# A change to a kernel

A Trainium2 kernel in raw Bass. Each change is traced through the code before it is run; then its result is given, and at the end why.

## The inputs

From the reference program:

~~~python
D_MODEL = 1024
BATCH = 1
SEQ = 1024
DEPTH = 1
DEC_BATCH = 8
DEC_SEQ = 8
PAST_LEN = 4096
PAGE_SIZE = 128
NSA_HEADS = 8
NSA_KV_HEADS = 2
NSA_HD = 64
CMP_BLOCK = 32
CMP_STRIDE = 16
SEL_BLOCK = 64
SEL_TOPN = 8
WINDOW = 512
Q_BLOCK = 128
FORCED_BONUS = 1e4
GDN_HEADS = 4
GDN_HD = 128
GDN_CONV = 4
GDN_CHUNK = 64
MEM_TOKENS = 256
XA_HEADS = 4
XA_HD = D_MODEL // XA_HEADS
D_FF = 2816
FFN_CONV = 3
ROPE_THETA = 10000.0
EPS = 1e-6
NEG = -1e30
NSA_Q_W = NSA_HEADS * NSA_HD
NSA_KV_W = 3 * 2 * NSA_KV_HEADS * NSA_HD
NSA_GATE_W = 3 * NSA_HEADS
GDN_W = GDN_HEADS * GDN_HD
MIX_W = NSA_Q_W + GDN_W
XA_W = XA_HEADS * XA_HD
IN_SPLITS = (NSA_Q_W, NSA_KV_W, NSA_GATE_W, 3 * GDN_W, GDN_W, GDN_HEADS, GDN_HEADS)
IN_COLS = NSA_Q_W + NSA_KV_W + NSA_GATE_W + 4 * GDN_W + 2 * GDN_HEADS
kernel_name = 'hymba_nsa_gdn_convffn_step'
~~~

The reference program's inputs, by name, type and shape:

~~~text
x_prompt: float32 [1, 1024, 1024]
x_sample: float32 [8, 8, 1024]
mem_prompt: float32 [1, 256, 1024]
cache_nsa_kv: float32 [1, 320, 128, 4, 2, 64]
cache_nsa_win: float32 [1, 8, 512, 2, 2, 64]
state_gdn: float32 [1, 8, 4, 128, 128]
cache_gdn_conv: float32 [1, 8, 3, 1536]
cache_ffn_conv: float32 [1, 8, 2, 5632]
cache_mem_kv: float32 [1, 8, 256, 2, 4, 256]
page_table: int32 [8, 32]
attn_norm_w: float32 [1, 1024]
w_in: float32 [1, 1024, 3360]
nsa_q_norm_w: float32 [1, 64]
nsa_k_norm_w: float32 [1, 3, 64]
cmp_pe: float32 [1, 2, 32, 64]
cmp_w: float32 [1, 2, 32, 64, 64]
gdn_conv_w: float32 [1, 4, 1536]
gdn_a_log: float32 [1, 4]
gdn_dt_bias: float32 [1, 4]
gdn_norm_w: float32 [1, 128]
w_out: float32 [1, 1024, 1024]
mem_norm_w: float32 [1, 1024]
w_xk: float32 [1, 1024, 1024]
w_xv: float32 [1, 1024, 1024]
xk_norm_w: float32 [1, 256]
xattn_norm_w: float32 [1, 1024]
w_xq: float32 [1, 1024, 1024]
xq_norm_w: float32 [1, 256]
w_xo: float32 [1, 1024, 1024]
ffn_norm_w: float32 [1, 1024]
w_up: float32 [1, 1024, 5632]
ffn_conv_w: float32 [1, 3, 5632]
ffn_conv_b: float32 [1, 5632]
w_down: float32 [1, 2816, 1024]
~~~

## The kernel

This version passes the check below. Parts that the changes do not touch are left out, as marked.

~~~python
from contextlib import ExitStack
import concourse.bass as bass
from concourse import mybir
F32 = mybir.dt.float32
I32 = mybir.dt.int32
ALU = mybir.AluOpType
ACT = mybir.ActivationFunctionType
AX = mybir.AxisListType.X
ds = bass.ds
P = 128
D = 1024
KD = D // P
SEQ = 1024
NB, NT = 8, 8
SAMP = NB * NT
TOK = SEQ + SAMP
NTILE = 9
# ... lines 18 to 35 left out
WIN = 512
# ... lines 37 to 39 left out
class Stage:
    def __init__(self, nc, name):
        self.nc, self.name, self.ctx, self.sems = nc, name, ExitStack(), []
    def sb(self, name, shape, dt=F32):
        return self.ctx.enter_context(self.nc.sbuf_tensor(f"{self.name}_{name}", shape, dt))
    def ps(self, name, shape=(P, 512), dt=F32):
        return self.ctx.enter_context(self.nc.psum_tensor(f"{self.name}_{name}", list(shape), dt))
    def sem(self, name):
        s = self.nc.alloc_semaphore(f"{self.name}_{name}")
        self.sems.append(s)
        return s
# ... lines 51 to 64 left out
def stage_delta(nc, io, scr, gT, cum, gates, ident, half, keys):
    H, N = 4, 7
    SAMPLE, PAIRS = 8, 4
    LO, HI = slice(0, 64), slice(64, P)
    with Stage(nc, "delta") as st:
# ... lines 70 to 76 left out
        vx = st.sb("vx", [SAMP, 2, NB, P])
        bsel = st.sb("bsel", [SAMP, NB])
# ... lines 79 to 183 left out
        def cols(t):
            return slice(t * P, (t + 1) * P)
# ... lines 186 to 197 left out
        def hd(h):
            return slice(h * P, (h + 1) * P)
# ... lines 200 to 205 left out
        def heads_of(b, r=slice(0, P)):
            return b[r, :].rearrange("p (h n) -> p h n", h=H)
        with nc.Block() as block:
            @block.sync
            def _(sp):
# ... lines 211 to 219 left out
                for b in range(NB):
                    sp.dma_start(io["win_s"][b, 0:WIN - NT, :], io["cache_win"][b, NT:WIN, :]).then_inc(keys.copied, 16)
                    sp.dma_start(io["win_s"][b, WIN - NT:WIN, :], io["wrows"][SEQ + b * NT:SEQ + (b + 1) * NT, :]).then_inc(keys.copied, 16)
# ... lines 223 to 228 left out
                for t in range(2 * PAIRS):
# ... lines 230 to 234 left out
                    if t == 3:
                        sp.wait_ge(state_out, 64)
                        for n in range(4):
                            r, two = slice(2 * n * P, 2 * (n + 1) * P), slice(2 * n, 2 * n + 2)
                            sp.dma_start(keys.rows()[:, two, :], io["rows"][r, 0:384].rearrange("(t p) n -> p t n", p=P)).then_inc(keys.rows_here[n], 16)
                            sp.dma_start(keys.win_keys()[:, two, :], io["wrows"][r, 0:P].rearrange("(t p) n -> p t n", p=P)).then_inc(keys.rows_here[n], 16)
# ... lines 241 to 246 left out
            def _(pe):
# ... lines 248 to 256 left out
                def decay_rows(t):
                    mask = cum[:, 1 if t == SAMPLE else 0, :]
                    per_head(ring("gc", t), lambda h: gates[:, t, 28 + h:29 + h].to_broadcast([P, P]), lambda h: mask).then_inc(ring_done, 1)
# ... lines 260 to 344 left out
                def sample_states(h0):
# ... lines 346 to 349 left out
                    for h in range(h0, h0 + 2):
                        for b in range(NB):
                            t = slice(b * NT, (b + 1) * NT)
# ... lines 353 to 382 left out
                pe.matmul(tiles(w_bank[:, 0:32]), cum[:, 0, :], gates[:, 0:8, 28:32], start=True, stop=True)
                pe.matmul(w_bank[:, 32:36], cum[:, 1, :], gates[:, 8, 28:32], start=True, stop=True)
                pe.matmul(tiles(w_bank[:, 36:68]), whole, gates[:, 0:8, 28:32], start=True, stop=True)
                pe.matmul(w_bank[:, 68:72], cum[:, 2, :], gates[:, 8, 28:32], start=True, stop=True).then_inc(sums_done, 1)
# ... lines 387 to 631 left out
            def _(dve):
# ... lines 633 to 649 left out
                def matrix(t):
                    r = ring_of("kk", t)
                    dve.wait_ge(dec_ready, nth_front(t) + 1)
                    for h in range(H):
                        dve.scalar_tensor_tensor(bm_of(t)[:, h, :], r[:, hd(h)], gates[:, t, 24 + h:25 + h], bm_of(t)[:, h, :], ALU.mult, ALU.mult)
# ... lines 655 to 663 left out
                def values_out(t):
                    r, s = heads_of(ring_of("vt", t)), slot(t)
                    release(dve.tensor_tensor(vb[s][:, :, :], r, col(gates[:, t, 24:28]), ALU.mult))
# ... lines 667 to 709 left out
                def sample_values():
                    dve.wait_ge(back_turned, 1)
                    dve.wait_ge(u_ready[1], 1)
                    dve.tensor_tensor(vn[0:SAMP, :, :], u[1][0:SAMP, :, :], heads_of(w_bank, slice(0, SAMP)), ALU.subtract).then_inc(svn_ready, 1)
                def sample_outputs():
                    dve.wait_ge(sout_done, 1)
                    dve.wait_ge(oin_ready, 1)
                    dve.tensor_tensor(o_in[:, :, :], o_in[:, :, :], heads_of(w_bank, slice(0, SAMP)), ALU.add).then_inc(o_summed, 1)
                def spread(h):
                    dve.tensor_tensor(vx[:, h % 2, :, :], vn[0:SAMP, h, :].unsqueeze(1).to_broadcast([SAMP, NB, P]),
                                      bsel[:, :].unsqueeze(2).to_broadcast([SAMP, NB, P]), ALU.mult).then_inc(vx_ready, 1)
# ... lines 721 to 743 left out
                dve.tensor_tensor(ex[:, 0, :].rearrange("p (t h) -> p t h", h=H), ex[:, 0, :].rearrange("p (t h) -> p t h", h=H), gates[:, :, 24:28], ALU.mult)
# ... lines 745 to 829 left out
def stage_front(nc, io, scr, gT, cum, gates, ident, half):
    SEGS = [(0, 512), (512, 1024), (1024, 1312), (1312, 1824)]
    NORMED = 8
    with Stage(nc, "front") as st:
# ... lines 834 to 842 left out
        conv_buf = st.sb("conv_buf", [P, GCH, NB, 3])
# ... lines 844 to 851 left out
        xs = st.sb("xs", [P, NB, NT + 3])
# ... lines 853 to 871 left out
        cleared = st.sem("cleared")
# ... lines 873 to 900 left out
        with nc.Block() as block:
            @block.sync
            def _(sp):
                rows, wrows = io["rows"], io["wrows"]
# ... lines 905 to 919 left out
                def store(i):
                    row = slice(i * P, (i + 1) * P)
                    sp.wait_ge(nat_kept, 4 * i + 4)
                    sp.wait_ge(rows_ready, i + 1)
                    for out, src in [(scr["qc"][row, :], normed[:, 0:8, :]), (scr["qr"][row, :], rot[:, 0:8, :]),
                                     (rows[row, 0:128], normed[:, 8:10, :]), (rows[row, 256:384], rot[:, 10:12, :]),
                                     (wrows[row, 0:128], rot[:, 12:14, :])]:
                        sp.dma_start(out, src.rearrange("p a b -> p (a b)")).then_inc(stored, 16)
                    for out, src in [(rows[row, 128:256], nat[:, 640:768]), (rows[row, 384:512], nat[:, 896:1024]),
                                     (wrows[row, 128:256], nat[:, 1152:1280]), (scr["z"][row, :], z[:, :]),
                                     (scr["misc"][row, :], gates[:, i, :])]:
# ... lines 931 to 951 left out
            def _(pe):
                pe.wait_ge(cleared, 1)
# ... lines 954 to 1004 left out
            def _(act):
                act.wait_ge(cleared, 1)
# ... lines 1007 to 1031 left out
                def tile(i):
# ... lines 1033 to 1045 left out
                    act.activation(gates[:, i, 0:28], wide[:, 2, 256:284], ACT.Sigmoid, scale=scale)
# ... lines 1047 to 1068 left out
            def _(dve):
# ... lines 1070 to 1076 left out
                dve.sem_inc(cleared, 1)
# ... lines 1078 to 1115 left out
                def heads(i):
# ... lines 1117 to 1145 left out
                    dve.tensor_tensor(gates[:, i, 28:32], y[:, :], a_log[:, :], ALU.mult).then_inc(rows_ready, 1)
# ... lines 1147 to 1160 left out
class Keys:
    def __init__(self, nc, ctx):
# ... lines 1163 to 1165 left out
        self.rows_here = [nc.alloc_semaphore(f"keys_rows_here{n}") for n in range(4)]
        self.copied = nc.alloc_semaphore("keys_copied")
    def states(self):
        return self.room[:, :].rearrange("p (h b n) -> p h b n", h=4, b=NB)
    def rows(self):
# ... lines 1171 to 1173 left out
def stage_channels_and_delta(nc, io, scr, ident, half, ctx):
    with ExitStack() as own:
        gT = own.enter_context(nc.sbuf_tensor("gT", [P, GCH, TOKP], F32))
        cum = own.enter_context(nc.sbuf_tensor("cum", [P, 3, P], F32))
        gates = own.enter_context(nc.sbuf_tensor("gates", [P, NTILE, 32], F32))
        stage_front(nc, io, scr, gT, cum, gates, ident, half)
        keys = Keys(nc, ctx)
        stage_delta(nc, io, scr, gT, cum, gates, ident, half, keys)
    return keys
def stage_prompt_keys(nc, io, scr, ident, half, keys, kbias, vbias, ks, kw, kc, vs, vw, vc, ahead, queries):
    NK, NC = SEQ // P, 66
    wblk = keys.wblk
    with Stage(nc, "pk") as st:
        pe_in = st.sb("pe_in", [P, 2, 32])
        rows, wk, here = keys.rows(), keys.win_keys(), keys.rows_here
# ... lines 1189 to 1208 left out
        with nc.Block() as block:
            @block.sync
            def _(sp):
# ... lines 1212 to 1215 left out
                for k in range(2):
                    queries.load(sp, scr, k)
                    queries.load_flags(sp, io, k)
                    queries.load_gates(sp, scr, k)
                sp.dma_start(queries.wmask[:, :], io["win_mask"]).then_inc(queries.const_here, 16)
                load_mem_weights(sp, io, ahead, 0)
                sp.dma_start(vs[:, :, :], io["rows"][0:SEQ, 384:512].rearrange("(t p) n -> p t n", p=P)).then_inc(v_here, 16)
                sp.dma_start(vw[:, 4:, :], io["wrows"][0:SEQ, 128:256].rearrange("(t p) n -> p t n", p=P)).then_inc(v_here, 16)
# ... lines 1224 to 1231 left out
            def _(pe):
                for t in range(NK):
# ... lines 1234 to 1237 left out
                    for n in range(3):
                        pe.transpose(turned[s][:, n * P:(n + 1) * P], rows[:, t, n * P:(n + 1) * P], ident[:, :])
# ... lines 1240 to 1286 left out
def stage_nsa_prompt_attend(nc, io, scr, ident, half, ks, kw, kc, vs, vw, vc, ahead, queries):
# ... lines 1288 to 1328 left out
    with Stage(nc, "pa") as st:
        qz, gates, bonus, ok, wmask = queries.qz, queries.gates, queries.bonus, queries.ok, queries.wmask
        q_here, ok_here, gates_here, const_here = queries.here, queries.ok_here, queries.gates_here, queries.const_here
# ... lines 1332 to 1364 left out
        cleared = st.sem("cleared")
# ... lines 1366 to 1387 left out
        with nc.Block() as block:
            @block.sync
            def _(sp):
                def load(k):
# ... lines 1392 to 1397 left out
                    queries.load_gates(sp, scr, k)
# ... lines 1399 to 1432 left out
            def _(pe):
# ... lines 1434 to 1448 left out
                def turn_q(k):
                    pe.wait_ge(q_here[k % 2], 64 * (k // 2 + 1))
                    for n in range(2):
                        out = turn(front_turn(k, n))
                        for g in range(4):
                            t = pe.transpose(out[:, g * P:(g + 1) * P], qz[:, k % 2, n, g, :, :].rearrange("p a b -> p (a b)"), ident[:, :])
# ... lines 1455 to 1466 left out
                def cmp_scores(k):
                    out = slot(front_chunk(k))
                    pe.wait_ge(t_ready, front_turn(k, 1) + 1)
                    for g in range(4):
                        for kv in range(2):
                            d = slice(HD * kv, HD * (kv + 1))
                            m = pe.matmul(out[:, kv, g * 64:(g + 1) * 64], qT[d, k % 2, 0, g, :], kc[d, :], start=True, stop=True)
                    m.then_inc(qk_done, 1)
                def scores(v, c):
# ... lines 1476 to 1479 left out
                    for (kind, g2, part, lo, n), at in pieces(k)[c]:
                        for kv in range(2):
                            d = slice(HD * kv, HD * (kv + 1))
# ... lines 1483 to 1498 left out
                def use_cmp(u):
# ... lines 1500 to 1504 left out
                    for kv in range(2):
                        d = slice(HD * kv, HD * (kv + 1))
                        pe.matmul(po[d, 0:256], vc[:, d], pcT[:, k % 3, 4 * kv + 2 * gp:4 * kv + 2 * gp + 2, :].rearrange("p a b -> p (a b)"),
                                  start=True, stop=False, skip_group_check=True)
                def use_block(u, i):
# ... lines 1510 to 1513 left out
                    for kv in range(2):
                        d = slice(HD * kv, HD * (kv + 1))
# ... lines 1516 to 1647 left out
            def _(pool):
# ... lines 1649 to 1687 left out
                pool.wait_ge(cleared, 1)
# ... lines 1689 to 1706 left out
            def _(dve):
# ... lines 1708 to 1724 left out
                def cmp_probs(k):
# ... lines 1726 to 1736 left out
                    dve.wait_ge(gates_here[k % 3], 16 * (k // 3 + 1))
                    if k:
                        dve.wait_ge(t_done, front_turn(k - 1, 3) + 1)
                    dve.tensor_tensor(sg[:, :, :], sc[:, :, :], gates[:, k % 3, 0:24:3].unsqueeze(2).to_broadcast([P, 8, 64]), ALU.mult).then_inc(sg_ready, 1)
# ... lines 1741 to 1780 left out
                def weigh(v):
# ... lines 1782 to 1789 left out
                    for kv in range(2):
                        h = 4 * kv + 2 * gp
                        m = dve.tensor_tensor(sums[:, v % 3, 2 * kv:2 * kv + 2, :], sums[:, v % 3, 2 * kv:2 * kv + 2, :],
                                              gates[:, k % 3, 3 * h:3 * h + 6].rearrange("p (g c) -> p g c", c=3)[:, :, 1:3], ALU.mult)
# ... lines 1794 to 1801 left out
                dve.sem_inc(cleared, 1)
# ... lines 1803 to 1847 left out
class Ahead:
    MAIN = [(0, 0), (0, 1), (0, 2), (1, 0), (1, 1)]
    def __init__(self, nc, ctx):
        self.pages = ctx.enter_context(nc.sbuf_tensor("ahead_pages", [1, NB * NPAGE], I32))
# ... lines 1852 to 1870 left out
class Queries:
    def __init__(self, nc, ctx):
        def sb(name, shape):
            return ctx.enter_context(nc.sbuf_tensor(f"queries_{name}", shape, F32))
        self.qz = sb("qz", [P, 2, 2, 4, 2, HD])
        self.gates = sb("gates", [P, 3, 32])
# ... lines 1877 to 1879 left out
        self.here = [nc.alloc_semaphore(f"queries_here{n}") for n in range(2)]
        self.ok_here = [nc.alloc_semaphore(f"queries_ok_here{n}") for n in range(2)]
        self.gates_here = [nc.alloc_semaphore(f"queries_gates_here{n}") for n in range(3)]
        self.const_here = nc.alloc_semaphore("queries_const_here")
    def load(self, sp, scr, k):
        for n, name in enumerate(("qc", "qr")):
            for kv in range(2):
                src = scr[name][k * P:(k + 1) * P, 256 * kv:256 * (kv + 1)].rearrange("p (g d) -> p g d", d=HD)
                sp.dma_start(self.qz[:, k % 2, n, :, kv, :], src).then_inc(self.here[k % 2], 16)
# ... lines 1889 to 1891 left out
    def load_gates(self, sp, scr, k):
        sp.dma_start(self.gates[:, k % 3, :], scr["misc"][k * P:(k + 1) * P, :]).then_inc(self.gates_here[k % 3], 16)
def stage_nsa_prompt(nc, io, scr, ident, half, kbias, vbias, keys, front, ahead):
    with ExitStack() as ctx:
        def sb(name, shape):
            return ctx.enter_context(nc.sbuf_tensor(name, shape, F32))
# ... lines 1898 to 1903 left out
def stage_nsa(nc, io, scr, ident, half, keys, front, after):
    ahead = Ahead(nc, after)
    with ExitStack() as ctx:
        def sb(name, shape):
            return ctx.enter_context(nc.sbuf_tensor(name, shape, F32))
# ... lines 1909 to 1912 left out
def stage_nsa_sample_attend(nc, io, scr, ident, kbias, vbias, ahead, keys):
    NS, R, BP = 8, 3, NB // 2
    STEPS = BP * NS
    CARRY = 129
    with Stage(nc, "ns") as st:
        last = st.sb("last", [P, 4, 512])
        cT = st.sb("cT", [P, 2, 16, 2, CARRY])
        wab = st.sb("wab", [P, 2, 16, 2, HD])
        kcmp = st.sb("kcmp", [P, 2, 256])
        vT = st.sb("vT", [P, 2, 256])
        vcmp = st.sb("vcmp", [P, 2, 2, P])
        vs2 = st.sb("vs2", [P, 2, 3, NPAGE // 2, P])
        ssel = st.sb("ssel", [P, 3, PAST // 2])
        snew = st.sb("snew", [P, 2, NT])
        win_v = st.sb("win_v", [P, 2, 4, P])
        new_k = st.sb("new_k", [NT, 2, 2, P])
        new_v = st.sb("new_v", [NT, 2, 2, P])
        kwT = st.sb("kwT", [P, 2, WIN])
        knT = st.sb("knT", [P, 2, 2 * NT])
        qz = st.sb("qz", [P, 2, P])
        qT = st.sb("qT", [P, 2, 2, P])
        gates = st.sb("gates", [P, 4, 3])
        gsum = st.sb("gsum", [P, P])
        bonus = st.sb("bonus", [P, 65])
        newb = st.sb("newb", [P, NT])
        winb = st.sb("winb", [P, WIN + NT])
        pc = st.sb("pc", [P, 256])
        swin = st.sb("swin", [P, 2, WIN + NT])
        pp = st.sb("pp", [P, 264])
        imp = st.sb("imp", [P, 65])
        top = st.sb("top", [P, 8])
        rep = st.sb("rep", [P, 65])
        mx = st.sb("mx", [P, 8])
        sums = st.sb("sums", [P, 2, 3])
        parts = st.sb("parts", [P, 5])
        pT = st.sb("pT", [P, 2, 512])
        o = st.sb("o", [P, HD])
        sc = [st.ps(f"sc{k}") for k in range(2)]
        pt = [st.ps(f"pt{k}") for k in range(2)]
        cc = [st.ps(f"cc{k}") for k in range(2)]
        mi = st.ps("mi")
# ... lines 1954 to 1959 stand in the diff
        wv_here = st.sem("wv_here")
        wab_here = st.sem("wab_here")
        here = [[st.sem(f"here{b2}{r}") for r in range(R)] for b2 in range(2)]
        c_kept = [st.sem(f"c_kept{b2}") for b2 in range(2)]
        v_kept = [st.sem(f"v_kept{b2}") for b2 in range(2)]
        sc_done = st.sem("sc_done")
        sc_kept = st.sem("sc_kept")
        kw_done = st.sem("kw_done")
        q_ready = st.sem("q_ready")
        ns_done = st.sem("ns_done")
        nk_kept = st.sem("nk_kept")
        cc_done = st.sem("cc_done")
        kc_kept = st.sem("kc_kept")
        vc_kept = st.sem("vc_kept")
        cs_done = st.sem("cs_done")
        v_turned = st.sem("v_turned")
        v_ready = st.sem("v_ready")
        carg_ready = st.sem("carg_ready")
        cexp_done = st.sem("cexp_done")
        p_ready = st.sem("p_ready")
        imp_done = st.sem("imp_done")
        imp_kept = st.sem("imp_kept")
        warg_ready = st.sem("warg_ready")
        wexp_done = st.sem("wexp_done")
        arg_ready = st.sem("arg_ready")
        exp_done = st.sem("exp_done")
        r_done = st.sem("r_done")
        r_ready = [st.sem(f"r_ready{k}") for k in range(2)]
        pv_done = st.sem("pv_done")
        o_ready = st.sem("o_ready")
        o_out = st.sem("o_out")
        ROUNDS = [("c", 0, 2)] + [("s", 4 * s, 4) for s in range(NS)] + [("n", 0, 2), ("w", 0, 4)]
        NR = len(ROUNDS)
        PLAN = {3: range(0, 4), 4: range(4, 7), 5: range(7, NR)}
        ITEMS = NS + 1
        ROWS = [slice(64 * b2, 64 * b2 + 64) for b2 in range(2)]
        def page_ring(b2, g):
            return last if (b2, g % R) == (1, 2) else ahead.ring(b2, g % R)
        def pages_of(b2, g):
            if (b2, g) in ahead.MAIN:
                return ahead.first_here[b2, g], 64
            return here[b2][g % R], 64 * (g // R + (0 if (b2, g % R) in ahead.MAIN else 1))
        def scored(g):
            return ITEMS * (g // NS) + g % NS + 2
        def third(bp, s):
# ... lines 2005 to 2010 stand in the diff
                def load_q(bp):
                    for b2 in range(2):
                        for kv in range(2):
                            r = slice(64 * b2 + 32 * kv, 64 * b2 + 32 * kv + 32)
# ... lines 2015 to 2025 stand in the diff
                        sp.dma_start(new_v[:, b2, 0, :], io["rows"][tokens(bp, b2), 384:512]).then_inc(wv_here, 16)
                        sp.dma_start(new_v[:, b2, 1, :], io["wrows"][tokens(bp, b2), P:2 * P]).then_inc(wv_here, 16)
                def load_pages(g):
                    if g >= R:
                        sp.wait_ge(c_kept[0], g - R + 1)
                        sp.wait_ge(v_kept[0], g - R + 1)
                        sp.wait_ge(sc_done, scored(g - R))
                    for k in range(4):
                        at = 2 * (g // NS) * NPAGE + 4 * (g % NS) + k
                        page = sp.value_load(ahead.pages[0:1, at:at + 1], min_val=0, max_val=POOL - 1)
                        sp.dma_start(page_ring(0, g)[:, k, :], io["cache_kv"][ds(page, 1), :, :].rearrange("a i n -> (a i) n")).then_inc(here[0][g % R], 16)
                def store_o(bp):
                    sp.wait_ge(o_ready, bp + 1)
                    for b2 in range(2):
# ... lines 2040 to 2048 stand in the diff
                        load_pages(g)
                    if s == 5 and bp < BP - 1:
# ... lines 2051 to 2057 stand in the diff
                            sp.wait_ge(pv_done, NR * bp)
                        load_window_values(bp)
                for b2 in range(2):
                    sp.wait_ge(c_kept[b2], STEPS)
                    sp.wait_ge(v_kept[b2], STEPS)
                sp.wait_ge(sc_done, scored(STEPS - 1))
                for n in range(2):
                    sp.dma_start(ahead.out_weights(n), io["w_out"].rearrange("(k p) n -> p k n", p=P)[:, 4 * n:4 * n + 4, :]).then_inc(ahead.wo_here[n], 16)
                store_o(BP - 1)
                sp.wait_ge(o_out, 64 * BP)
                sp.wait_ge(keys.copied, 256)
            @block.gpsimd
            def _(pool):
                def load_pages(g):
                    if g >= R:
                        pool.wait_ge(c_kept[1], g - R + 1)
                        pool.wait_ge(v_kept[1], g - R + 1)
                        pool.wait_ge(sc_done, scored(g - R))
                    for k in range(4):
                        at = (2 * (g // NS) + 1) * NPAGE + 4 * (g % NS) + k
                        page = pool.value_load(ahead.pages[0:1, at:at + 1], min_val=0, max_val=POOL - 1)
                        pool.dma_start(page_ring(1, g)[:, k, :], io["cache_kv"][ds(page, 1), :, :].rearrange("a i n -> (a i) n")).then_inc(here[1][g % R], 16)
                load_pages(R - 1)
                for g in range(STEPS):
                    if 1 <= g <= STEPS - R:
                        load_pages(g + R - 1)
                    bp, s = g // NS, g % NS
                    for b2 in range(2):
                        pool.wait_ge(*pages_of(b2, g))
                        if bp and s >= 4:
                            pool.wait_ge(pv_done, NR * (bp - 1) + s - 2)
                        elif bp > 1:
                            pool.wait_ge(pv_done, NR * (bp - 2) + s + 6)
# ... lines 2091 to 2103 stand in the diff
                    if bp:
                        act.wait_ge(ns_done, bp)
                    act.activation(knT[:, :, :].rearrange("p a b -> p (a b)"), mi[:, 256:256 + 4 * NT], ACT.Copy).then_inc(q_ready, 1)
                def keep(g):
                    bp, s = g // NS, g % NS
                    for b2 in range(2):
                        act.wait_ge(*pages_of(b2, g))
                        if s % 4 == 0 and g:
                            act.wait_ge(cc_done, 2 * bp + s // 4)
                        if s == 4:
                            act.activation(cT[:, :, :, b2, 0:1].rearrange("p c e n -> p (c e n)"),
                                           cT[:, :, :, b2, CARRY - 1:CARRY].rearrange("p c e n -> p (c e n)"), ACT.Copy)
                        at = 1 + 32 * (s % 4)
                        act.activation(cT[:, :, :, b2, at:at + 32].rearrange("p c e (k n) -> p (c e) k n", k=4),
                                       page_ring(b2, g)[:, :, 0:256].rearrange("p k (a n) -> p a k n", n=8), ACT.Copy).then_inc(c_kept[b2], 1)
                def cmp_exp(bp):
                    act.wait_ge(carg_ready, bp + 1)
                    act.activation(pc[:, 0:255], mi[:, 0:255], ACT.Exp, bias=mx[:, 0:1], accum_out=sums[:, bp % 2, 0:1]).then_inc(cexp_done, 1)
                def win_exp(bp):
                    act.wait_ge(warg_ready, bp + 1)
                    act.activation(swin[:, bp % 2, :], swin[:, bp % 2, :], ACT.Exp, bias=mx[:, 2:3], accum_out=sums[:, bp % 2, 2:3]).then_inc(wexp_done, 1)
                def exps(bp):
                    act.wait_ge(arg_ready, bp + 1)
                    for k in range(4):
                        part = ssel[:, third(bp, 2 * k), 1024 * (k % 2):1024 * (k % 2 + 1)]
                        act.activation(part, part, ACT.Exp, bias=mx[:, 1:2], accum_out=parts[:, k:k + 1]).then_inc(exp_done, 1)
                    part = snew[:, bp % 2, :]
                    act.activation(part, part, ACT.Exp, bias=mx[:, 1:2], accum_out=parts[:, 4:5]).then_inc(exp_done, 1)
                def take(bp, r):
                    act.wait_ge(r_done, bp * NR + r + 1)
                    if r >= 2:
                        act.wait_ge(pv_done, bp * NR + r - 1)
                    if ROUNDS[r][0] == "n":
                        act.activation(pT[0:NT, 1, 0:2 * P], pt[1][0:NT, 0:2 * P], ACT.Copy).then_inc(r_ready[1], 1)
                    else:
                        act.activation(pT[:, 1, :], pt[1][:, :], ACT.Copy).then_inc(r_ready[1], 1)
                def attend(bp, s):
                    for r in PLAN[s]:
                        if r % 2:
                            take(bp, r)
                window(0)
                for bp in range(BP):
                    g = NS * bp
                    for s in range(NS):
                        keep(g + s)
                        if s == 0 and bp:
# ... lines 2150 to 2155 stand in the diff
                            attend(bp - 1, s)
                        if s == 6 and bp < BP - 1:
                            window(bp + 1)
                cmp_exp(BP - 1)
                exps(BP - 1)
                for s in PLAN:
                    attend(BP - 1, s)
            @block.tensor
            def _(pe):
                pe.wait_ge(cleared, 1)
                def window(bp):
                    pe.wait_ge(q_here, 128 * (bp + 1))
                    pe.wait_ge(wk_here, 96 * (bp + 1))
                    if bp > 1:
                        pe.wait_ge(imp_kept, bp - 1)
                    for n in range(2):
                        pe.transpose(mi[:, n * P:(n + 1) * P], qz[:, n, :], ident[:, :])
                    for b2 in range(2):
                        for k in range(2):
                            at = 256 + (2 * b2 + k) * NT
                            t = pe.transpose(mi[:, at:at + NT], new_k[:, b2, k, :], ident[0:NT, 0:NT])
                    t.then_inc(kw_done, 1)
                def window_scores(bp):
                    pe.wait_ge(q_ready, bp + 1)
                    if bp:
                        pe.wait_ge(sc_kept, ITEMS * bp - 1)
                    out = sc[ITEMS * bp % 2]
                    for b2 in range(2):
                        m = pe.matmul(out[ROWS[b2], :], qT[:, bp % 2, 1, ROWS[b2]], kwT[:, b2, :], start=True, stop=True)
                    m.then_inc(sc_done, 1)
                    for b2 in range(2):
                        m = pe.matmul(mi[ROWS[b2], 0:2 * NT], qT[:, bp % 2, 1, ROWS[b2]], knT[:, b2, :], start=True, stop=True)
                    m.then_inc(ns_done, 1)
                def scores(g):
                    bp, s = g // NS, g % NS
# ... lines 2191 to 2234 left out
                def attend(bp, step):
# ... lines 2236 to 2247 left out
                    def use(r):
                        what, at, k = ROUNDS[r]
                        pe.wait_ge(r_ready[r % 2], bp * ((NR + 1 - r % 2) // 2) + r // 2 + 1)
                        for x in range(k):
                            for b2 in range(2):
                                rows = ROWS[b2]
                                p = pT[:, r % 2, x * P + 64 * b2:x * P + 64 * b2 + 64]
                                if what == "c":
                                    mm = pe.matmul(ac[rows, 0:P], p, vcmp[:, b2, x, :], start=(x == 0), stop=(x == 1))
                                elif what == "s":
                                    mm = pe.matmul(ac[rows, P:2 * P], p, vs2[:, b2, third(bp, at // 4), (at + x) % 16, :], start=(r == 1 and x == 0), stop=False, skip_group_check=True)
                                elif what == "w":
                                    mm = pe.matmul(ac[rows, 2 * P:3 * P], p, win_v[:, b2, x, :], start=(x == 0), stop=False, skip_group_check=True)
                                elif x == 0:
                                    mm = pe.matmul(ac[rows, P:2 * P], p[0:NT, :], new_v[:, b2, 0, :], start=False, stop=True, skip_group_check=True)
# ... lines 2263 to 2271 left out
                        for b2 in range(2):
                            pe.wait_ge(v_kept[b2], NS * bp + NS)
                        pe.wait_ge(wv_here, 96 * (bp + 1))
                        if bp:
                            pe.wait_ge(o_ready, bp)
                        turn(0)
                    for r in PLAN[step]:
                        if r + 1 < NR:
                            if r >= 1:
                                pe.wait_ge(r_ready[(r + 1) % 2], bp * ((NR + 1 - (r + 1) % 2) // 2) + (r + 1) // 2)
                            if ROUNDS[r + 1][0] in "sn":
                                pe.wait_ge(exp_done, bp * 5 + r // 2 + 1)
                            turn(r + 1)
                        use(r)
                window(0)
                for bp in range(BP):
                    g = NS * bp
                    window_scores(bp)
                    for s in range(NS):
                        scores(g + s)
                        if s == 0 and bp:
                            cmp_scores(bp - 1)
                            turn_values(bp - 1)
                        if s == 1 and bp:
                            importance(bp - 1)
                        if s == 3:
                            compress(bp, 0)
                        if s in PLAN and bp:
                            attend(bp - 1, s)
                        if s == 6 and bp < BP - 1:
                            window(bp + 1)
                    compress(bp, 1)
                cmp_scores(BP - 1)
                turn_values(BP - 1)
                importance(BP - 1)
                for s in PLAN:
# ... lines 2308 to 2314 stand in the diff
                dve.memset(vcmp[:, :, :, :], 0.0)
                dve.memset(imp[:, :], 0.0)
                dve.memset(cT[:, :, :, :, 0:1].rearrange("p c e b n -> p (c e b n)"), 0.0)
# ... lines 2318 to 2324 stand in the diff
                    dve.wait_ge(sc_done, item + 1)
                    dve.tensor_copy(ssel[:, third(bp, s), 512 * (s % 4):512 * (s % 4 + 1)], sc[item % 2][:, :]).then_inc(sc_kept, 1)
                def keep_compressed(bp, h):
                    lo = 1 - h
                    at = 127 * h
                    n = 127 + h
                    dve.wait_ge(cc_done, 2 * bp + h + 1)
                    for kv, out in enumerate(cc):
                        d, half = ROWS[kv], ROWS[1 - kv]
                        made = out[:, 0:256].rearrange("p (b n) -> p b n", b=2)[:, :, lo:lo + n]
                        dve.tensor_scalar(kcmp[d, :, at:at + n], made[d], kbias[d, 0:1], None, ALU.add).then_inc(kc_kept, 1)
                        dve.tensor_copy(vT[half, :, at:at + n], made[half]).then_inc(vc_kept, 1)
                def cmp_max(bp):
                    dve.wait_ge(cs_done, bp + 1)
                    dve.tensor_reduce(mx[:, 0:1], mi[:, 0:255], AX, ALU.max)
                    dve.drain()
                    dve.tensor_scalar(mx[:, 0:1], mx[:, 0:1], -1.0, None, ALU.mult).then_inc(carg_ready, 1)
                def keep_values(bp):
                    dve.wait_ge(v_turned, bp + 1)
                    turned = pt[0][:, :].rearrange("p (b x n) -> p b x n", b=2, x=2)
                    for kv in range(2):
                        d, half = ROWS[kv], ROWS[1 - kv]
                        dve.tensor_tensor(vcmp[:, :, 0, d], turned[:, :, 0, half], vbias[:, d].unsqueeze(1).to_broadcast([P, 2, HD]), ALU.add)
                        dve.tensor_tensor(vcmp[0:127, :, 1, d], turned[0:127, :, 1, half], vbias[0:127, d].unsqueeze(1).to_broadcast([127, 2, HD]), ALU.add)
                    dve.drain()
                    dve.sem_inc(v_ready, 1)
                def cmp_probs(bp):
                    dve.wait_ge(cexp_done, bp + 1)
                    s0 = sums[:, bp % 2, 0:1]
                    dve.tensor_scalar(s0, s0, 1e-30, None, ALU.max)
                    dve.drain()
                    dve.reciprocal(s0, s0)
                    dve.drain()
                    dve.tensor_scalar(pc[:, 0:255], pc[:, 0:255], s0, None, ALU.mult).then_inc(p_ready, 1)
                def keep_window(bp):
# ... lines 2360 to 2379 left out
                        dve.tensor_tensor(imp[:, 0:64], imp[:, 0:64], at(k), ALU.add)
                    dve.drain()
                    dve.tensor_tensor(rep[:, :], imp[:, :], bonus[:, :], ALU.add)
                    dve.drain()
                    dve.max(top[:, :], rep[:, :])
                    dve.drain()
                    dve.match_replace(rep[:, :], top[:, :], rep[:, :], 3 * NEG)
                    dve.drain()
                    dve.tensor_scalar(rep[:, :], rep[:, :], 3 * NEG, NEG, ALU.not_equal, ALU.mult)
                    dve.drain()
                def mask(bp, q):
                    s3 = ssel[:, third(bp, 4 * q), :].rearrange("p (s n) -> p s n", n=64)
                    dve.tensor_tensor_reduce(s3, s3, rep[:, 32 * q:32 * q + 32].unsqueeze(2).to_broadcast([P, 32, 64]), 1.0, NEG, ALU.add, ALU.max,
                                             mx[:, 4 + q:5 + q])
                def sel_max(bp):
                    dve.tensor_reduce(mx[:, 6:7], snew[:, bp % 2, :], AX, ALU.max)
                    dve.drain()
                    dve.tensor_reduce(mx[:, 1:2], mx[:, 4:7], AX, ALU.max)
                    dve.drain()
                    dve.tensor_scalar(mx[:, 1:2], mx[:, 1:2], -1.0, None, ALU.mult).then_inc(arg_ready, 1)
                def take(bp, s):
                    for r in PLAN[s]:
                        if r % 2 == 0:
                            dve.wait_ge(r_done, bp * NR + r + 1)
                            if r >= 2:
                                dve.wait_ge(pv_done, bp * NR + r - 1)
                            n = ROUNDS[r][2] * P
                            dve.tensor_copy(pT[:, 0, 0:n], pt[0][:, 0:n]).then_inc(r_ready[0], 1)
                def finish(bp):
                    dve.wait_ge(exp_done, bp * 5 + 5)
                    dve.wait_ge(wexp_done, bp + 1)
                    s2 = sums[:, bp % 2, 1:3]
                    dve.tensor_reduce(sums[:, bp % 2, 1:2], parts[:, :], AX, ALU.add)
                    dve.drain()
                    dve.tensor_scalar(s2, s2, 1e-30, None, ALU.max)
# ... lines 2415 to 2420 stand in the diff
                    if bp:
                        dve.wait_ge(o_out, 64 * bp)
                    for k in range(3):
                        for q in range(4):
                            r = slice(32 * q, 32 * q + 32)
                            src = ac[r, k * P + HD * (q % 2):k * P + HD * (q % 2) + HD]
                            if k == 0:
                                dve.tensor_scalar(o[r, :], src, gates[r, bp, 0:1], None, ALU.mult)
                            else:
                                dve.scalar_tensor_tensor(o[r, :], src, sums[r, bp % 2, k:k + 1], o[r, :], ALU.mult, ALU.add)
                        dve.drain()
                    dve.sem_inc(o_ready, 1)
                for bp in range(BP):
                    g = NS * bp
                    keep_window(bp)
                    for s in range(NS):
                        keep_scores(g + s)
                        if s == 0 and bp:
                            cmp_max(bp - 1)
                            keep_values(bp - 1)
                            cmp_probs(bp - 1)
                        if s == 1 and bp:
                            choose(bp - 1)
                            mask(bp - 1, 0)
                        if s == 2 and bp:
                            mask(bp - 1, 1)
                            sel_max(bp - 1)
                        if s == 3:
                            keep_compressed(bp, 0)
                        if s in PLAN and bp:
                            take(bp - 1, s)
                            if s == 5:
                                finish(bp - 1)
                    keep_compressed(bp, 1)
                cmp_max(BP - 1)
# ... lines 2456 to 2464 left out
def stage_trunk(nc, io, scr, ident, half, ahead):
# ... lines 2466 to 2468 left out
    with Stage(nc, "tr") as st:
# ... lines 2470 to 2492 left out
        w2, t2, kT, v, rows = [early[:, e - n:e] for n, e in zip(sizes, ends)]
# ... lines 2494 to 2501 left out
        buf = w3[:, 7088:7792].rearrange("p (c b k) -> p c b k", b=NB, k=2)
        y = [small[:, n * TOK:(n + 1) * TOK] for n in range(2)]
        xp = [small[:, 2176 + 1026 * n:3202 + 1026 * n] for n in range(2)]
        xs = [small[:, 4228 + 80 * n:4308 + 80 * n].rearrange("p (b t) -> p b t", b=NB) for n in range(2)]
# ... lines 2506 to 2523 left out
        p_s = rows[:, 0:MEM]
        pT_s = rows[:, MEM:2 * MEM].rearrange("p (c n) -> p c n", c=2)
# ... lines 2526 to 2535 left out
        cleared = st.sem("cleared")
# ... lines 2537 to 2602 left out
        with nc.Block() as block:
# ... lines 2604 to 2735 left out
            def _(pe):
# ... lines 2737 to 2769 left out
                def turn_stats(i):
                    pe.wait_ge(st_kept, 3 * i + 3)
                    for t in range(9):
# ... lines 2773 to 2775 left out
                        mm = pe.transpose(m[1][0:n, (t % 4) * P:(t % 4 + 1) * P], rows[:, t * P:t * P + n], ident[:, :])
# ... lines 2777 to 2826 left out
                def sample_values(g):
# ... lines 2828 to 2837 left out
                    for n in range(2):
                        for c in range(2):
                            for b in range(4):
                                r = slice(32 * b, 32 * b + 32)
# ... lines 2842 to 2966 left out
            def _(act):
# ... lines 2968 to 2985 left out
                def keep_stats(i, g):
                    a, b = GROUPS[g][1:]
                    act.wait_ge(st_done, 3 * i + g + 1)
                    act.activation(rows[:, a:b], m[0][:, 0:b - a], ACT.Copy).then_inc(st_kept, 1)
# ... lines 2990 to 3061 left out
            def _(dve):
# ... lines 3063 to 3066 left out
                dve.sem_inc(cleared, 1)
# ... lines 3068 to 3205 left out
                tok = lambda x: x.rearrange("p (b t) -> p b t", t=NT)
                with dve.Fori(0, FT) as fi:
                    for n in range(2):
# ... lines 3209 to 3214 left out
                        dve.tensor_tensor(xs[n][:, :, 2:], tok(acc[n][:, 2, SEQ - 2 * PART:LAST]), tok(rbc[:, SEQ:TOK]), ALU.mult)
# ... lines 3216 to 3219 left out
                        yp, ys = y[n][:, 0:SEQ], tok(y[n][:, SEQ:])
# ... lines 3221 to 3258 left out
        front, after = ExitStack(), ctx.enter_context(ExitStack())
# ... lines 3260 to 3262 left out
OUTS = {
    "yT": (D, TOKP), "rows": (TOKP, 512), "wrows": (TOKP, 256), "gstate_p": (4, P, P), "gstate_s": (NB, 4, P, P),
    "gconvT": (3 * GW, 27), "fconvT": (2 * FF, 18), "mem_kv": (MEM, 2048), "win_s": (NB, WIN, 256),
}
SCRATCH = {
    "qc": (TOKP, 512), "qr": (TOKP, 512), "z": (TOKP, 512), "misc": (TOKP, 32), "mix": (TOKP, 1024), "mixT": (4, P, TOKP),
    "fs": (SAMP, XH), "h1T": (D, TOK), "h2T": (D, TOK),
}
def kernel(**inputs):
# ... lines 3272 to 3284 left out
    a["cache_winT"] = g["cache_nsa_win"].reshape(NB, WIN, 2, P)[:, :, 0].transpose(0, 2, 1)
    a["cache_win"] = g["cache_nsa_win"].reshape(NB, WIN, 256)
    a["state_gdn"] = g["state_gdn"].reshape(NB, 4, P, P)
    a["gconv_bufT"] = g["cache_gdn_conv"].reshape(NB * 3, 3 * GW).T
    a["fconv_bufT"] = g["cache_ffn_conv"].reshape(NB * 2, 2 * FF).T
    cm = g["cache_mem_kv"].reshape(NB, MEM, 2, D)
    a["cache_memT"] = cm[:, :, 0].transpose(0, 2, 1)
    a["cache_memV"] = cm[:, :, 1]
    a["pages"] = g["page_table"].reshape(1, NB * NPAGE)
# ... lines 3294 to 3312 left out
    io = {k: nc.dram_tensor(f"in_{k}", v.shape, mybir.dt.from_np(v.dtype), kind="ExternalInput").ap()
          for k, v in arrays.items()}
    for k, shape in OUTS.items():
        io[k] = nc.dram_tensor(f"out_{k}", shape, F32, kind="ExternalOutput").ap()
    scr = {k: nc.dram_tensor(f"scr_{k}", shape, F32, kind="Internal").ap() for k, shape in SCRATCH.items()}
# ... lines 3318 to 3324 left out
    return (
        c(y[:SEQ]).reshape(1, SEQ, D), c(y[SEQ:TOK]).reshape(NB, NT, D),
        c(o["rows"][:SEQ]).reshape(1, 1, SEQ, 4, 2, HD), c(o["wrows"][SEQ - WIN:SEQ]).reshape(1, 1, WIN, 2, 2, HD),
        c(o["gstate_p"]).reshape(1, 1, 4, P, P), c(gconv[:3]).reshape(1, 1, 3, 3 * GW),
        c(fconv[:2]).reshape(1, 1, 2, 2 * FF), c(o["mem_kv"]).reshape(1, 1, MEM, 2, XH, XD),
        c(o["rows"][SEQ:TOK]).reshape(1, NB, NT, 4, 2, HD), c(o["win_s"]).reshape(1, NB, WIN, 2, 2, HD),
        c(o["gstate_s"]).reshape(1, NB, 4, P, P), c(gconv[3:]).reshape(1, NB, 3, 3 * GW),
        c(fconv[2:]).reshape(1, NB, 2, 2 * FF),
    )
def shape_constants():
# ... lines 3335 to 3337 left out
    pos = np.concatenate([np.arange(SEQ), np.tile(PAST + np.arange(NT), NB), np.zeros(TOKP - TOK)]).astype(f32)
# ... lines 3339 to 3350 left out
    out["bsel"] = (np.arange(SAMP)[:, None] // NT == np.arange(NB)[None, :]).astype(f32)
# ... lines 3352 to 3367 left out
~~~

## The check

Each version is built for the chip and then run in the instruction-level simulator with its race detector on. The run must end, and the outputs must be finite and agree with the reference within bounds. A version can fail by a data race, a semaphore race, a deadlock, NaN or inf, wrong values, a read of memory that it has not written, or a refusal by the build. The simulator fills memory that was never written with NaN and refuses most reads of bytes that still belong to an earlier tile.

## Change 1, to the kernel above

~~~diff
--- before.py
+++ after.py
@@ -1954,6 +1954,7 @@
         ac = st.ps("ac")
         const_here = st.sem("const_here")
         cleared = st.sem("cleared")
+        q_cleared = st.sem("q_cleared")
         q_here = st.sem("q_here")
         gates_here = st.sem("gates_here")
         wk_here = st.sem("wk_here")
@@ -2005,6 +2006,11 @@
             return (2 * bp + s // 4) % 3
         def tokens(bp, b2):
             return slice(SEQ + (2 * bp + b2) * NT, SEQ + (2 * bp + b2 + 1) * NT)
+        def load_window_keys(sp, bp):
+            for b2 in range(2):
+                sp.dma_start(kwT[:, b2, :], io["cache_winT"][2 * bp + b2, :, :]).then_inc(wk_here, 16)
+                sp.dma_start(new_k[:, b2, 0, :], io["wrows"][tokens(bp, b2), 0:P]).then_inc(wk_here, 16)
+                sp.dma_start(new_k[:, b2, 1, :], io["rows"][tokens(bp, b2), 256:384]).then_inc(wk_here, 16)
         with nc.Block() as block:
             @block.sync
             def _(sp):
@@ -2015,11 +2021,6 @@
                             for n, name in enumerate(("qc", "qr")):
                                 src = scr[name][tokens(bp, b2), 256 * kv:256 * (kv + 1)].rearrange("t (g d) -> g t d", g=4)
                                 sp.dma_start(qz[r, n, HD * kv:HD * (kv + 1)], src).then_inc(q_here, 16)
-                def load_window_keys(bp):
-                    for b2 in range(2):
-                        sp.dma_start(kwT[:, b2, :], io["cache_winT"][2 * bp + b2, :, :]).then_inc(wk_here, 16)
-                        sp.dma_start(new_k[:, b2, 0, :], io["wrows"][tokens(bp, b2), 0:P]).then_inc(wk_here, 16)
-                        sp.dma_start(new_k[:, b2, 1, :], io["rows"][tokens(bp, b2), 256:384]).then_inc(wk_here, 16)
                 def load_window_values(bp):
                     for b2 in range(2):
                         sp.dma_start(win_v[:, b2, :, :], io["cache_win"][2 * bp + b2, :, P:2 * P].rearrange("(t p) n -> p t n", p=P)).then_inc(wv_here, 16)
@@ -2040,9 +2041,8 @@
                         for kv in range(2):
                             r = slice(64 * b2 + 32 * kv, 64 * b2 + 32 * kv + 32)
                             sp.dma_start(scr["mix"][tokens(bp, b2), 0:512].rearrange("t (g k d) -> k g t d", g=4, k=2)[kv], o[r, :]).then_inc(o_out, 16)
-                sp.wait_ge(cleared, 1)
+                sp.wait_ge(q_cleared, 1)
                 load_q(0)
-                load_window_keys(0)
                 for g in range(1, STEPS):
                     bp, s = g // NS, g % NS
                     if g >= R:
@@ -2051,7 +2051,7 @@
                         sp.wait_ge(q_ready, bp + 1)
                         load_q(bp + 1)
                         sp.wait_ge(ns_done, bp + 1)
-                        load_window_keys(bp + 1)
+                        load_window_keys(sp, bp + 1)
                     if s == 7:
                         if bp:
                             store_o(bp - 1)
@@ -2091,13 +2091,17 @@
                         pool.tensor_copy(vs2[:, b2, third(bp, s), 4 * (s % 4):4 * (s % 4) + 4, :], page_ring(b2, g)[:, :, 384:512]).then_inc(v_kept[b2], 1)
             @block.scalar
             def _(act):
+                load_window_keys(act, 0)
                 for dst, name in ((newb, "samp_new"), (winb, "samp_win"), (gsum, "gsum"), (bonus, "samp_bonus")):
                     act.dma_start(dst[:, :], io[name]).then_inc(const_here, 16)
+                act.wait_ge(q_here, 128)
+                act.wait_ge(wk_here, 96)
                 act.dma_start(wab[:, :, :, :, :], io["cmp_wab"]).then_inc(wab_here, 16)
-                for b in range(NB):
-                    tok = slice(SEQ + b * NT, SEQ + (b + 1) * NT)
-                    r = slice(64 * (b % 2), 64 * (b % 2) + 64)
-                    act.dma_start(gates[r, b // 2, :], scr["misc"][tok, 0:24].rearrange("t (h c) -> h t c", c=3)).then_inc(gates_here, 16)
+                def load_gates():
+                    for b in range(NB):
+                        tok = slice(SEQ + b * NT, SEQ + (b + 1) * NT)
+                        r = slice(64 * (b % 2), 64 * (b % 2) + 64)
+                        act.dma_start(gates[r, b // 2, :], scr["misc"][tok, 0:24].rearrange("t (h c) -> h t c", c=3)).then_inc(gates_here, 16)
                 def window(bp):
                     act.wait_ge(kw_done, bp + 1)
                     act.activation(qT[:, bp % 2, :, :].rearrange("p a b -> p (a b)"), mi[:, 0:256], ACT.Copy, scale=HD ** -0.5)
@@ -2150,6 +2154,8 @@
                             cmp_exp(bp - 1)
                         if s == 1:
                             win_exp(bp)
+                            if bp == 0:
+                                load_gates()
                         if s == 3 and bp:
                             exps(bp - 1)
                         if s in PLAN and bp:
@@ -2308,7 +2314,7 @@
                     attend(BP - 1, s)
             @block.vector
             def _(dve):
-                dve.memset(qz[:, :, :], 0.0)
+                dve.memset(qz[:, :, :], 0.0).then_inc(q_cleared, 1)
                 dve.memset(pp[:, :], 0.0)
                 dve.memset(pc[:, :], 0.0)
                 dve.memset(kcmp[:, :, :], 0.0)
@@ -2318,7 +2324,6 @@
                 dve.drain()
                 dve.sem_inc(cleared, 1)
                 dve.wait_ge(const_here, 64)
-                dve.wait_ge(gates_here, 128)
                 def keep_scores(g):
                     bp, s = g // NS, g % NS
                     item = ITEMS * bp + s + 1
@@ -2415,6 +2420,7 @@
                     dve.drain()
                     dve.reciprocal(s2, s2)
                     dve.drain()
+                    dve.wait_ge(gates_here, 128)
                     dve.tensor_tensor(s2, s2, gates[:, bp, 1:3], ALU.mult)
                     dve.drain()
                     dve.wait_ge(pv_done, bp * NR + NR)
~~~

### Trace

1. The hunks, in order.
 - Stage "ns" gets one more semaphore, `q_cleared`.
 - `load_window_keys` moves out of the sync block and takes the issuing engine. It writes `kwT` and `new_k` and increments `wk_here` (six DMAs, 96).
 - The old sync-local definition goes.
 - SP waits `q_cleared` instead of `cleared` before `load_q(0)`, and no longer loads the first window keys.
 - SP passes itself for `bp + 1`.
 - ACT issues `load_window_keys(act, 0)` first, then four constants, then waits `q_here` 128 and `wk_here` 96, then loads `wab`. The gates loads become `load_gates()`.
 - `load_gates()` is called after `win_exp(0)`.
 - The `qz` memset increments `q_cleared`.
 - DVE's wait `gates_here` 128 leaves the prologue and enters `finish`.

2. `q_cleared`. The writer is `dve.memset(qz[:, :, :], 0.0).then_inc(q_cleared, 1)`. The increment sits on the engine instruction itself; the Trainium skill's PSUM page says engine-attached updates fire on completion. SP then passes `sp.wait_ge(q_cleared, 1)` and overwrites parts of `qz`, so memset and DMA are ordered. There is one increment and one waiter, and the final value is 1.

3. Does PE still see the zero halves of `qz`? `window(0)` transposes whole `qz[:, n, :]`. PE passes `pe.wait_ge(cleared, 1)`, which follows all memsets and a `dve.drain()`, and then `q_here` 128. `load_q(0)` issues 2 x 2 x 2 = 8 DMAs, or 128. Both kinds of bytes are ordered before the read.

4. What else did SP's old wait on `cleared` protect? The memsets cover `qz, pp, pc, kcmp, vcmp, imp, cT`. SP's DMA destinations are `qz`, `kwT`, `new_k`, `new_v`, `win_v`, page rings, out-weight space and DRAM. Of the cleared buffers only `qz` is an SP destination, and it is closed by step 2. SP's later page loads go to `page_ring`, not to any cleared tensor.

5. First window keys on ACT. `kwT` [P,2,512] and `new_k` [8,2,2,P] have no other first writer, and no memset touches them. Could the destination still be in use from an earlier stage? The two new DMA targets come from the same stage allocation as `newb`, `winb`, `gsum` and `bonus`, which ACT also fills at block entry, and as `qz`, which DVE writes at block entry. The old order reached `kwT` after `cleared`, but that semaphore comes from DVE memsets and says nothing about an older DMA. So protection has to come from the end of the earlier block. Those block ends are in lines left out; nothing printed shows an outstanding DMA into freed space. `ahead` buffers, which can be in flight across stages, are held by another context.

6. Sources. `io["cache_winT"]` is an input. `rows` and `wrows` rows 1024 to 1087 are stored in stage "front" by SP with `stored`; the wait on it is left out. Since then `stage_delta` reads `wrows` sample rows and `keys.copied` counts those reads; reads against reads do not conflict.

7. `wk_here` counts. bp=0: six increments of 16 from ACT, value 96. bp=1: SP adds 96 only after `sp.wait_ge(ns_done, 1)`. `ns_done` 1 comes from PE's `window_scores(0)`, after PE's `wk_here` 96 and after ACT's `q_ready` 1. ACT's own new wait `wk_here` 96 precedes `window(0)`, which makes `q_ready` 1. Can an SP increment help meet either wait of 96? No: both waiters have passed before SP may issue. The same holds at bp=2 (wait 288 follows `ns_done` 2) and at bp=3 (384). Two issuing queues share the semaphore, but never in flight together, which is the case the DMA page warns about.

8. Rewrite of `kwT` and `new_k` at bp=1. The last readers of bp=0 are PE's transposes of `new_k` (before `kw_done`) and the score matmuls on `kwT`. These matmuls come before those that raise `ns_done`, and matmuls complete in program order by the TensorE page. SP waits `ns_done`, so the second load stays ordered.

9. ACT's new `q_here` wait of 128. SP's next additions come from `load_q(1)`, after `sp.wait_ge(q_ready, 1)`. ACT raises that in `window(0)`, later than its own wait. So only the first eight DMAs can meet the wait.

10. Is there a cycle? ACT waits for SP's `q_here`; SP waits only for `q_cleared`; the DVE memset of `qz` is DVE's first instruction with no wait. ACT's `wk_here` DMAs are already issued. DVE then needs `const_here` 64, whose four DMAs ACT issues before its waits. PE needs `cleared`, `q_here` and `wk_here`. None of those needs ACT to pass its waits. `wab` is loaded after them; its consumer, in left-out lines, still gets the same 16 on `wab_here`, and ACT issues that load without PE's compress at s=3.

11. `load_gates()` at bp=0, s=1. `win_exp(0)` needs `warg_ready` 1 from DVE's `keep_window(0)`, which precedes DVE's `keep_scores(0)`. DVE no longer blocks on `gates_here` there. Had that wait stayed in the prologue, ACT would wait for DVE and DVE for ACT; the removed line breaks it. The call happens once, eight DMAs, 128.

12. Who reads `gates` before the new wait? In printed DVE code the first read is `dve.tensor_tensor(s2, s2, gates[:, bp, 1:3], ALU.mult)`, directly after `dve.wait_ge(gates_here, 128)`. The later `gates[r, bp, 0:1]` scalars come after it. `cmp_probs`, `sel_max`, `mask` and `take` name no gates. `keep_window` and the head of `choose` are partly in lines 2360 to 2379 left out. The tail at 2456 to 2464 runs after `load_gates()`, but its lines are unseen.

13. Every byte of `gates`: b=0..7 fills rows 0-63 or 64-127 at column b//2 = 0..3, so all [128,4,3] are written. `finish(0)` runs at bp=1, s=5, far after ACT's bp=0, s=1; the wait is satisfied for each later bp as the count stays at 128. `gates` is never rewritten.

14. Does `finish` at bp=1, s=5 gain a cycle? The `gates_here` DMAs depend only on ACT having reached bp=0, s=1, which depends on DVE's `keep_window(0)`. Both are one pair earlier.

15. ACT neighbours. The first ACT compute is still `window(0)` behind `kw_done` 1, which follows `cleared`. So `keep(g)` writing `cT` stays ordered after the `cT` memset. The DMAs ACT issues are plain, same dtype, DRAM to SBUF with the same patterns as before, legal on HWDGE. Pool's code is untouched.

16. Weighing. The count moves (96, 128, 128, 1) all match, the removed waits have replacements, and no cycle appears. The riskiest new access is the ACT-issued load of `kwT` and `new_k` at block entry beside SP's later loads on the same `wk_here`. Its later side is closed by `sp.wait_ge(ns_done, bp + 1)`. Remaining doubt lies in unseen reads of `gates` and the left-out block ends. The forecast is a pass.

Verdict before the run: it passes the check (chance of passing: 88 in 100).

### Result

The version passed the check. It also gave the right result on a Trainium2 chip.

## Why change 1 passed

A near version deadlocked:

~~~text
DeadlockException: Deadlock detected!
simulate(): machine quiescent with 15 timeline(s) still parked — deadlock:
  Core 0: DVE waits for ACT, ACT waits for DVE.
  The program has branches, so an instruction said to be still to come may never run.
  Core 0: DVE is stuck at I-15112 (EventSemaphore, just before kernel.py:2369): ns_gates_here (Sem130) is 0 and must be >= 128. ACT I-12894 (DMACopy, kernel.py:2104) would add 16, but comes 1 instruction after I-12893, where ACT is stuck; 7 more instructions would add to it.
[cut]
~~~

From that version to this one:

~~~diff
--- before.py
+++ after.py
@@ -2325,5 +2325,4 @@
                 dve.sem_inc(cleared, 1)
                 dve.wait_ge(const_here, 64)
-                dve.wait_ge(gates_here, 128)
                 def keep_scores(g):
                     bp, s = g // NS, g % NS
@@ -2422,4 +2421,5 @@
                     dve.reciprocal(s2, s2)
                     dve.drain()
+                    dve.wait_ge(gates_here, 128)
                     dve.tensor_tensor(s2, s2, gates[:, bp, 1:3], ALU.mult)
                     dve.drain()
~~~

The easiest place to break was the order between the gates loads and the wait for them. `load_gates()` now stands behind `win_exp(bp)` on ACT, and `win_exp(0)` starts with `act.wait_ge(warg_ready, bp + 1)`. The trace places the matching increment in DVE's `keep_window(0)`, whose body is left out.

The near version kept `dve.wait_ge(gates_here, 128)` in DVE's prologue, before `keep_window(0)`. DVE then waited for DMAs that ACT had not issued, and ACT waited for DVE. The message says this: DVE is stuck at I-15112 with `ns_gates_here` at 0 against 128. The first DMA that would add 16, I-12894, comes one instruction after I-12893, where ACT is stuck, and seven more follow. That I-12893 is the window exponential waiting on `warg_ready` is likely; the printed part of the message names no semaphore for ACT.

The only differing lines move that wait into `finish`, just before `dve.tensor_tensor(s2, s2, gates[:, bp, 1:3], ALU.mult)`. `finish(0)` first runs at bp=1, s=5, while ACT issues the eight loads at bp=0, s=1, so 128 is reachable and the first printed read stays guarded. The rule, from the code and the message: a wait must not precede work that the issue of its own increments depends on.

The trace in hindsight. The forecast was right. Step 11 decided it: it names the very cycle that the near version then showed, and the removed prologue wait that breaks it. Steps 12 to 14 close the other side, the reads of `gates`. Step 5 rested on left-out block ends, step 6 on an unprinted wait for the row stores, step 11 on the unseen `warg_ready` increment, and step 12 on the left-out parts of `keep_window`, `choose` and the tail. The simulator pass, with its race detector and NaN fill, settles those doubts for the simulator. The right result on the chip shows one good run there, not that every order is safe.

To carry over. When DMA issue is moved later on a compute engine's queue, find what that engine waits for first, and check that every wait on those DMAs stands after the work that releases it and still before the first read.
